# A change to a kernel

A Trainium2 kernel in Tile for eight cores. Each change is traced through the code before it is run; then its result is given, and at the end why.

## The inputs

From the reference program:

~~~python
D_MODEL = 1024
BATCH = 1
SEQ = 1024
DEPTH = 1
N_MIXERS = 3
CHUNK = 64
Q_BLOCK = 128
RMS_EPS = 1e-6
LN_EPS = 1e-5
CONV_WIDTH = D_MODEL
CONV_K = 31
FOX_HEAD_DIM = 64
FOX_HEADS = D_MODEL // FOX_HEAD_DIM
FOX_WIDTH = FOX_HEADS * FOX_HEAD_DIM
SSM_WIDTH = D_MODEL
SSM_GROUP = 16
SSM_GROUPS = SSM_WIDTH // SSM_GROUP
SSM_STATE = 64
DT_MIN = 1e-3
DT_MAX = 1e-1
N_CONV_LAYERS = len(range(0, DEPTH, N_MIXERS))
N_FOX_LAYERS = len(range(1, DEPTH, N_MIXERS))
N_SSM_LAYERS = len(range(2, DEPTH, N_MIXERS))
kernel_name = "interleaved_conv_fox_s5_trunk"
~~~

The reference program's inputs, by name, type and shape, before any split over the cores:

~~~text
x: bfloat16 [1, 1024, 1024]
norm_g: bfloat16 [1, 1024]
a_w_in: bfloat16 [1, 1024, 3072]
a_conv_w: bfloat16 [1, 31, 1024]
a_conv_b: bfloat16 [1, 1024]
a_ln_g: bfloat16 [1, 1024]
a_ln_b: bfloat16 [1, 1024]
a_w_out: bfloat16 [1, 1024, 1024]
b_w_in: bfloat16 [0, 1024, 4112]
b_f_bias: bfloat16 [0, 16]
b_q_norm: bfloat16 [0, 64]
b_k_norm: bfloat16 [0, 64]
b_w_out: bfloat16 [0, 1024, 1024]
c_w_in: bfloat16 [0, 1024, 2048]
c_log_dt: bfloat16 [0, 64]
c_a_re: bfloat16 [0, 64, 64]
c_a_im: bfloat16 [0, 64, 64]
c_b_re: bfloat16 [0, 64, 64, 16]
c_b_im: bfloat16 [0, 64, 64, 16]
c_c_re: bfloat16 [0, 64, 16, 64]
c_c_im: bfloat16 [0, 64, 16, 64]
c_d: bfloat16 [0, 1024]
c_w_glu: bfloat16 [0, 1024, 1024]
c_b_glu: bfloat16 [0, 1024]
c_w_out: bfloat16 [0, 1024, 1024]
~~~

## The kernel

This version passes the check below.

~~~python
from contextlib import ExitStack
import numpy as np
import ml_dtypes
import concourse.bass as bass
from concourse import mybir
from concourse.masks import make_identity
from concourse.libnrt import PhysicalAddress, logical_to_physical_core_id, get_dma_mask_from_physical
BF = mybir.dt.bfloat16
F32 = mybir.dt.float32
ACTF = mybir.ActivationFunctionType
ALU = mybir.AluOpType
ET = mybir.EngineType
SYNC_CLASS = mybir.DependencyClass.Sync
SYNC_REASON = mybir.DependencyReason.DATA
GROUP = [list(range(8))]
AXES = ("core_a", "core_b", "hbm")
D = 1024
KT = 8
TAPS = 31
PIECES = ((0,), (1,), (2,), (3,), (4,), (5,), (6,), (7,))
ND = 5
NT = 4 * TAPS
DEPTH = 6
QUARTERS = (0, 2, 1, 3)
PARTS = (64, 32, 32)
RMS_EPS = 1e-6
LN_EPS = 1e-5
def input_shard_spec():
    return {
        "a_conv_w": (None, None, AXES),
        "a_conv_b": (None, AXES),
    }
def const_table():
    sel = np.zeros((128, 2, 8 * ND), np.float32)
    for g in range(4):
        for tap in range(TAPS):
            for half in range(2):
                j = 30 - tap + g + 4 * half
                if j < 8 * ND:
                    sel[g * TAPS + tap, half, j] = 1.0
    chan = np.zeros((128, 16), np.float32)
    chan[np.arange(128), np.arange(128) % 16] = 1.0
    grp = np.zeros((128, 4), np.float32)
    for g in range(4):
        grp[g * TAPS:(g + 1) * TAPS, g] = 1.0
    rep = np.zeros((128, 128), np.float32)
    for g in range(4):
        rep[np.arange(TAPS), g * TAPS + np.arange(TAPS)] = 1.0
    pad = np.zeros((128, 256 - 148 - 16 * ND), np.float32)
    return np.concatenate([sel.reshape(128, -1), chan, grp, rep, pad], axis=1).astype(ml_dtypes.bfloat16)
def peers(arm):
    node = arm.node_id_4
    me = arm.logical % 8
    base = arm.logical - me
    src = logical_to_physical_core_id(arm.logical, node)
    res = []
    for r in range(8):
        d = logical_to_physical_core_id(base + r, node)
        res.append((PhysicalAddress.from_phys(d, node_id=node), get_dma_mask_from_physical(src, d)))
    return me, res
def near_far(res):
    near = [r for r in range(1, 8) if res[r][1] == 0xffff]
    return near, [r for r in range(1, 8) if r not in near]
def runs(ranks):
    spans = []
    for r in ranks:
        if spans and spans[-1][1] == r:
            spans[-1][1] = r + 1
        else:
            spans.append([r, r + 1])
    return spans
def kernel(tc, ins, outs):
    nc = tc.nc
    out = outs[0][0].rearrange("(s h) k -> s h k", h=8)
    x = ins["x"][0].rearrange("(s h) k -> h s k", h=8)
    w_in = ins["a_w_in"][0].rearrange("(kt k) n -> k kt n", k=128)
    w_out2 = ins["a_w_out"][0].rearrange("(b p h) n -> h p b n", p=128, h=2)
    w_out4 = ins["a_w_out"][0].rearrange("(b p h) n -> h p b n", p=128, h=4)
    PSUM = bass.MemoryType.PSUM
    ctab = nc.inline_tensor(const_table(), name="ctab")
    V, S, P, T = nc.vector, nc.scalar, nc.gpsimd, nc.tensor
    sync = nc.sync
    with ExitStack() as stack:
        p = stack.enter_context(tc.tile_pool(name="s", bufs=1))
        ps = stack.enter_context(tc.tile_pool(name="ps", bufs=1, space=PSUM))
        stack.enter_context(tc.manual_schedule(engines={ET.PE, ET.Activation, ET.DVE, ET.SP, ET.Pool}))
        def bank(i, name, shape, dt=F32):
            return ps.tile(shape, dt, tag=f"b{i}", name=name)
        def sb(name, shape, dt=BF):
            return p.tile(shape, dt, name=name)
        xo = sb("xo", [128, D])
        wab = [sb(f"wab{i}", [128, n, 2, 128]) for i, n in enumerate((4, 2, 2))]
        ws = [sb(f"ws{kt}", [128, 4, 2, 32]) for kt in range(KT)]
        wg = [sb(f"wg{i}", [128, D]) for i in range(KT)]
        wo = sb("wo", [128, 8, D])
        ct = sb("ct", [128, 256])
        par = sb("par", [8, 128])
        cw = sb("cw", [TAPS, 128])
        cbias = sb("cbias", [128, 128])
        lnb = sb("lnb", [128, D])
        row0 = sb("row0", [128, 128])
        lng = sb("lng", [128, D])
        V.memset(lnb[:], 0.0)
        identf = sb("identf", [128, 128], F32)
        make_identity(nc, identf[:])
        ident = sb("ident", [128, 128])
        V.tensor_copy(ident[:], identf[:])
        ident = ident[:]
        V.memset(row0[:], 0.0)
        V.memset(row0[0:1, :], 1.0)
        for arm in tc.SwitchCoreId([ET.SP], n=128):
            me = arm.logical % 8
            for i in range(2):
                sync.dma_start(out=xo[:, 512 * i:512 * i + 512], in_=x[me, :, 512 * i:512 * i + 512])
            for i, (k0, k1) in enumerate(((0, 4), (4, 6), (6, 8))):
                for a in range(2):
                    if (i, a) == (0, 1):
                        sync.dma_start(out=par[:], in_=ins["norm_g"][0].rearrange("(r c) -> r c", r=8))
                    sync.dma_start(out=wab[i][:, :, a, :], in_=w_in[:, k0:k1, a * D + me * 128:a * D + me * 128 + 128])
                if i == 0:
                    sync.dma_start(out=lnb[0:1, :], in_=ins["a_ln_b"][0:1, :])
                    sync.dma_start(out=ct[:], in_=ctab[:, :])
        S.preload_act_table_set("sigmoid_and_others")
        sel = ct[:, 0:16 * ND].rearrange("p (h j) -> p h j", h=2)
        chan = ct[:, 16 * ND:16 + 16 * ND]
        rep = ct[0:TAPS, 20 + 16 * ND:20 + 16 * ND + NT]
        hn = [sb(f"hn{i}", [128, 8, len(q), 128]) for i, q in enumerate(PIECES)]
        rall = sb("rall", [128, 8, 1], F32)
        recv = [sb(f"recv{i}", [128, 8, n]) for i, n in enumerate(PARTS)]
        G = sb("G", [128, 8, D])
        cc = stack.enter_context(tc.collective(replica_groups=GROUP, shared_outs=[t[:] for t in hn + recv + [rall, G]], sems=20))
        P.dma_start(out=cw[:], in_=ins["a_conv_w"][0])
        mhalf = sb("mhalf", [128, 1], F32)
        V.memset(mhalf[:], -0.5)
        uT = [sb(f"uT{o}", [128, 2, 132]) for o in range(4)]
        for o in range(4):
            V.memset(uT[o][:, :, 0:4], 0.0)
        bd = sb("bd", [128, KT, 12, 16])
        V.memset(bd[:, :, 0:4, :], 0.0)
        V.memset(bd[:, :, 8:12, :], 0.0)
        def cols_of(ap, m):
            if m < 4:
                return ap.rearrange("k (b p h) -> k h b p", p=128, h=2)[:, 0, m]
            return ap.rearrange("k (b p h) -> k h b p", p=128, h=4)[:, 1 if m < 6 else 3, m % 2]
        warm = bank(7, "warm", [128, 1, 128])
        def warm_up(n, dst=warm):
            for _ in range(n):
                T.matmul(dst[:, 0, :], lhsT=ident, rhs=ident, start=True, stop=True)
        warm_up(13)
        hnp = [sb(f"hno{i}", [128, n, 128]) for i, n in enumerate((1, 1, 2, 2, 2))]
        hno = [hnp[0][:, 0], hnp[1][:, 0]] + [hnp[kt // 2 + 1][:, kt % 2] for kt in range(2, 8)]
        xT = [bank(t, f"xT{i}", [128, n, 128], BF) for i, (t, n) in enumerate(((0, 1), (1, 1), (2, 2), (3, 2), (5, 2)))]
        for kt in range(KT):
            T.transpose(xT[kt if kt < 2 else kt // 2 + 1][:, 0 if kt < 2 else kt % 2, :], xo[:, kt * 128:(kt + 1) * 128], ident)
            if kt == 3:
                warm_up(1)
        for i in range(5):
            (V.tensor_copy if i % 2 else S.copy)(hnp[i][:], xT[i][:])
        def all_gather(i):
            inc = cc.remote_dma_broadcast_einops(
                hn[i][:].rearrange("k r t s -> k r (t s)"), hno[i],
                remote_sem=cc.sems[i], repeat="R P F -> S P R F")
            cc.wait_inc(cc.sems[i], inc, acquire=[hn[i][:]])
        for i in range(5):
            all_gather(i)
        parT = bank(6, "parT", [128, 8], BF)
        T.transpose(parT[:], par[:], ident[0:8, 0:8])
        prm = sb("prm", [128, 8], F32)
        V.tensor_copy(prm[:], parT[:])
        nt = [bank(4 + i, f"nt{i}", [128, 4, 128]) for i in range(2)]
        def ln_bias(i):
            for m in range(4):
                T.matmul(nt[i][:, m, :], lhsT=cols_of(lnb[:], 4 * i + m), rhs=row0[:], start=(m == 0), stop=False, skip_group_check=True)
        warm_up(3)
        ln_bias(0)
        ss = sb("ss", [128, 2], F32)
        sq = sb("sq", [128, D])
        V.scalar_tensor_tensor(out=sq[:, 512:], in0=xo[:, 512:], scalar=1.0 / D, in1=xo[:, 512:], op0=ALU.mult, op1=ALU.mult,
                               accum_out=ss[:, 1:2])
        def scale_w(kt):
            src = wab[max(kt // 2 - 1, 0)][:, kt if kt < 4 else kt % 2].rearrange("k a (j o) -> k o a j", o=4)
            if kt in (1, 3):
                V.tensor_scalar(out=ws[kt][:], in0=src, scalar1=prm[:, kt:kt + 1], scalar2=None, op0=ALU.mult)
            else:
                S.activation(out=ws[kt][:], in_=src, func=ACTF.Copy, scale=prm[:, kt:kt + 1])
        cwp = bank(6, "cwp", [128, 128])
        T.matmul(cwp[0:NT, :], lhsT=rep, rhs=cw[:], start=True, stop=True)
        cw4 = sb("cw4", [128, 128])
        for kt in range(2):
            scale_w(kt)
        S.copy(cw4[0:NT, :], cwp[0:NT, :])
        for kt in range(2, 4):
            scale_w(kt)
        grp = sb("grp", [128, 4], F32)
        V.tensor_copy(grp[:], ct[:, 16 + 16 * ND:20 + 16 * ND])
        for g in range(4):
            V.tensor_scalar(out=bd[0:NT, :, 4 + g, :].rearrange("p (o b) c -> p o b c", b=2),
                            in0=cw4[0:NT, :].rearrange("p (c b o) -> p o b c", b=2, o=4),
                            scalar1=grp[0:NT, g:g + 1], scalar2=None, op0=ALU.mult)
        S.activation(out=sq[:, 0:512], in_=xo[:, 0:512], func=ACTF.Square, scale=D ** -0.5, accum_out=ss[:, 0:1])
        rs = sb("rs", [128, 1], F32)
        V.tensor_scalar(out=rs[:], in0=ss[:, 0:1], scalar1=ss[:, 1:2], scalar2=RMS_EPS, op0=ALU.add, op1=ALU.add)
        rr = sb("rr", [128, 1], F32)
        P.tensor_tensor(out=rr[:], in0=rs[:], in1=mhalf[:], op=ALU.pow)
        z = [bank(i, f"z{i}", [128, 8, 64]) for i in range(4)]
        def in_proj(i, os=range(4)):
            for t, kt in enumerate(PIECES[i]):
                for o in os:
                    for ph in range(8):
                        T.matmul(z[o][:, ph], lhsT=hn[i][:, ph, t, :], rhs=ws[kt][:, o].rearrange("k a j -> k (a j)"),
                                 start=(kt == 0 and ph == 0), stop=(kt == 7), skip_group_check=True)
        in_proj(0)
        inc = cc.remote_dma_broadcast_einops(rall[:].rearrange("p r o -> p r o"), rr[:], remote_sem=cc.sems[8], repeat="R P F -> S P R F")
        cc.wait_inc(cc.sems[8], inc, acquire=[rall[:]])
        rb = sb("rb", [128, 1])
        V.tensor_copy(rb[:], rr[:])
        for i in range(5, 8):
            all_gather(i)
        in_proj(1)
        tps = bank(6, "tps", [128, KT, 8 * ND])
        for b in range(KT):
            for half in range(2):
                T.matmul(tps[:, b, :], lhsT=bd[0:NT, b, 4 - 4 * half:12 - 4 * half].rearrange("p g c -> p (g c)"),
                         rhs=sel[0:NT, half, :], start=(b + half == 0), stop=(half == 1), skip_group_check=True)
        toep = sb("toep", [128, KT * ND, 8])
        V.tensor_copy(toep[:].rearrange("p a b -> p (a b)"), tps[:].rearrange("p a b -> p (a b)"))
        rqp = bank(7, "rqp", [128, 128])
        T.matmul(rqp[:], lhsT=rb[:].broadcast_to([128, 128]), rhs=ident, start=True, stop=True)
        rqb = sb("rqb", [128, 128])
        S.copy(rqb[:], rqp[:])
        hg = sb("hg", [128, KT, 128])
        def scale_own(kt):
            S.activation(out=hg[:, kt, :], in_=hno[kt], func=ACTF.Copy, scale=prm[:, kt:kt + 1])
        for kt in range(4):
            scale_own(kt)
        for kt in range(4, 8):
            scale_w(kt)
        for kt in range(4, 8):
            scale_own(kt)
        for i in range(2, 5):
            in_proj(i)
        W = [sb(f"W{o}", [128, 2 * ND, 16, 8]) for o in range(4)]
        gx = [sb(f"gx{i}", [128, 2, 128]) for i in range(4)]
        def build(eng, o):
            eng.tensor_tensor(out=W[o][:], in0=toep[:, 10 * o:10 * o + 10, None, :].broadcast_to([128, 10, 16, 8]),
                              in1=chan[:, None, :, None].broadcast_to([128, 10, 16, 8]), op=ALU.mult)
        def gate_rows(i):
            V.tensor_tensor(out=gx[i][:], in0=hg[:, 2 * i:2 * i + 2, :], in1=rqb[:, None, :].broadcast_to([128, 2, 128]), op=ALU.mult)
        build(V, 0)
        for t in [wg[i // 2][:, 512 * (i % 2):512 * (i % 2) + 1] for i in range(DEPTH)]:
            V.tensor_copy(t, W[0][:, 0, 0, 0:1])
        for o in QUARTERS[1:]:
            build(P, o)
        for i in range(2):
            gate_rows(i)
        chain = []
        def load(**kw):
            i = sync.dma_start(**kw)
            if len(chain) >= DEPTH:
                tc.add_manual_dep(i.ins, chain[-DEPTH].ins.name, mybir.DependencyInfo(SYNC_CLASS, SYNC_REASON), reason="few loads in flight")
            chain.append(i)
        def load_gate(i):
            for h in range(2):
                load(out=wg[i][:, 512 * h:512 * h + 512], in_=w_in[:, i, 2 * D + 512 * h:2 * D + 512 * h + 512])
        for i in range(KT - 1):
            load_gate(i)
            if i == 2:
                load(out=cbias[:], in_=ins["a_conv_b"][0:1, :].broadcast_to([128, 128]))
        load(out=lng[:], in_=ins["a_ln_g"][0:1, :].broadcast_to([128, D]))
        zr = [sb(f"zr{o}", [128, 8, 64]) for o in range(4)]
        th = [sb(f"th{o}", [128, 8, 32]) for o in range(4)]
        u = [sb(f"u{o}", [128, 8, 32]) for o in range(4)]
        send = [sb(f"send{i}", [128, 8, n]) for i, n in enumerate(PARTS)]
        sgT = [sb(f"sgT{i}", [128, n // 16, 128]) for i, n in enumerate(PARTS)]
        st = sb("st", [128, 3, 6], F32)
        mv = sb("mv", [128, 2], F32)
        y = [sb(f"y{n}", [128, 256]) for n in range(4)]
        def send_cols(i):
            inc = cc.remote_dma_broadcast_einops(recv[i][:], send[i][:], remote_sem=cc.sems[9 + i], rearrange="R P S F -> S P R F")
            cc.wait_inc(cc.sems[9 + i], inc, acquire=[recv[i][:]])
        zg = [bank(6, "zg0", [128, 4, 128]), bank(7, "zg1", [128, 2, 128])]
        first = (0, 4, 6)
        def gate(kt, ms):
            for m in ms:
                i = max(m // 2 - 1, 0)
                T.matmul(zg[i][:, m - first[i], :], lhsT=cols_of(wg[kt][:], m), rhs=gx[kt // 2][:, kt % 2],
                         start=(kt == 0 and m in first), stop=(kt == KT - 1), skip_group_check=True)
        def z_scale(o):
            V.tensor_tensor(out=zr[o][:], in0=z[o][:], in1=rall[:].broadcast_to([128, 8, 64]), op=ALU.mult)
            S.activation(out=th[o][:], in_=zr[o][:, :, 32:], func=ACTF.Sigmoid)
        def glu(o):
            V.tensor_tensor(out=u[o][:], in0=th[o][:], in1=zr[o][:, :, 0:32], op=ALU.mult)
        cvp = [None] * 4
        def u_transpose(o):
            cvp[o] = bank(o, f"cv{o}", [128, 4, 128])
            pt = cvp[o][:, 2:4]
            for b in range(2):
                T.matmul(pt[:, b, :], lhsT=u[o][:].rearrange("p h (c b) -> p (h c) b", b=2)[:, :, b], rhs=ident,
                         start=(b == 0), stop=True, skip_group_check=True)
            S.copy(uT[o][:, :, 4:], pt)
        cv = [None] * 4
        def conv(o):
            cv[o] = cvp[o][:, 0:2].rearrange("p b (c h) -> p b c h", h=8)
            for b in range(2):
                for d in range(ND):
                    T.matmul(cv[o][:, b].rearrange("p c h -> p (c h)"), lhsT=uT[o][:, b, 4 - d:132 - d],
                             rhs=W[o][:, b * ND + d].rearrange("p c h -> p (c h)"),
                             start=(b == 0 and d == 0), stop=(d == ND - 1), skip_group_check=True)
        def conv_out(o):
            if o % 2 == 0:
                dst = send[0][:].rearrange("p h (c b t) -> p t h c b", b=2, t=2)[:, o // 2]
            else:
                dst = send[1 + o // 2][:].rearrange("p h (c b) -> p h c b", b=2)
            return V.tensor_tensor(out=dst, in0=cv[o].rearrange("p b c h -> p h c b"),
                            in1=cbias[:].rearrange("p (c b o) -> p o c b", b=2, o=4)[:, o, None].broadcast_to([128, 8, 16, 2]), op=ALU.add)
        a, b, c, d = QUARTERS
        for o in (a, b, c):
            for i in (5, 6, 7):
                in_proj(i, [o])
            z_scale(o)
            if o == b:
                glu(a)
        in_proj(5, [d])
        u_transpose(a)
        in_proj(6, [d])
        in_proj(7, [d])
        glu(b)
        u_transpose(b)
        z_scale(d)
        conv(a)
        glu(c)
        u_transpose(c)
        conv(b)
        conv_out(a)
        glu(d)
        u_transpose(d)
        conv_out(b)
        send_cols(0)
        for i in range(2, 4):
            gate_rows(i)
        conv(c)
        mark = conv_out(c)
        send_cols(1)
        conv(d)
        conv_out(d)
        send_cols(2)
        S.preload_act_table_set("silu_and_others")
        chain[-DEPTH] = mark
        load_gate(KT - 1)
        late = []
        for n in range(4):
            cols = slice(n * 256, (n + 1) * 256)
            for m, src in ((0, w_out2[0, :, 0:2]), (2, w_out2[0, :, 2:4]), (4, w_out4[1]), (6, w_out4[3])):
                kw = dict(out=wo[:, m:m + 2, cols], in_=src[:, :, cols])
                if n == 3 and m > 0:
                    late.append(kw)
                else:
                    load(**kw)
        zg.append(bank(0, "zg2", [128, 2, 128]))
        ln_bias(1)
        for kt in range(6):
            gate(kt, range(6))
        for kt in range(6):
            gate(kt, range(6, 8))
        for i, ms in enumerate((range(4), range(4, 6), range(6, 8))):
            for kt in range(6, KT):
                gate(kt, ms)
            S.activation(out=sgT[i][:], in_=zg[i][:], func=ACTF.Silu)
        for i in range(3):
            V.bn_stats(st[:, i, :], recv[i][:].rearrange("p r c -> p (r c)"))
            if i == 1:
                V.tensor_scalar(out=st[:, 0, 2:3], in0=st[:, 0, 2:3], scalar1=D * LN_EPS, scalar2=None, op0=ALU.add)
        V.bn_aggr(mv[:], st[:].rearrange("p a b -> p (a b)"))
        lr = sb("lr", [128, 1], F32)
        P.tensor_tensor(out=lr[:], in0=mv[:, 1:2], in1=mhalf[:], op=ALU.pow)
        xg = [sb(f"xg{i}", [128, 8 * n]) for i, n in enumerate(PARTS)]
        dl = sb("dl", [128, 128])
        sv = [sb(f"sv{i}", [128, 2, 128]) for i in range(4)]
        vT = [sb(f"vT{i}", [128, 2, 128]) for i in range(4)]
        yp = [[bank(1, "yp0a", [128, 128]), bank(2, "yp0b", [128, 128])]] + [[bank(b, f"yp{n}", [128, 256])] for n, b in ((1, 3), (2, 6), (3, 7))]
        gains = [lng[:].rearrange("p (i h) -> p h i", h=h)[:, o] for h, o in ((2, 0), (4, 1), (4, 3))]
        def out_proj(n):
            w = 256 // len(yp[n])
            for m in range(-1, 8):
                for i, t in enumerate(yp[n]):
                    c = slice(n * 256 + i * w, n * 256 + i * w + w)
                    T.matmul(t[:], lhsT=ident if m < 0 else vT[m // 2][:, m % 2, :], rhs=xo[:, c] if m < 0 else wo[:, m, c],
                             start=(m < 0), stop=(m == 7))
        for i in range(3):
            V.scalar_tensor_tensor(out=xg[i][:], in0=recv[i][:].rearrange("p r c -> p (r c)"), scalar=mv[:, 0:1], in1=gains[i],
                                   op0=ALU.subtract, op1=ALU.mult)
            if i == 0:
                V.tensor_scalar(out=dl[:], in0=ident, scalar1=lr[:], scalar2=None, op0=ALU.mult)
            for b in range(PARTS[i] // 16):
                m = first[i] + b
                T.matmul(nt[m // 4][:, m % 4, :], lhsT=xg[i][:, 128 * b:128 * b + 128], rhs=dl[:], start=False, stop=True, skip_group_check=True)
        for j in range(4):
            S.activation(out=sv[j][:], in_=nt[j // 2][:, 2 * (j % 2):2 * (j % 2) + 2], func=ACTF.Silu)
            V.tensor_tensor(out=vT[j][:], in0=sv[j][:], in1=sgT[max(j - 1, 0)][:, 2 * (j == 1):2 * (j == 1) + 2], op=ALU.mult)
        for n in range(4):
            if n == 3:
                for arm in tc.SwitchCoreId([ET.SP, ET.Activation], n=128):
                    if arm.logical % 8 == 0:
                        S.dma_start(out=out[:, 0, 0:256], in_=y[0][:])
                    for kw in late:
                        i = S.dma_start(**kw)
                        tc.add_manual_dep(i.ins, copied.ins.name, mybir.DependencyInfo(SYNC_CLASS, SYNC_REASON), reason="after the first quarter")
            out_proj(n)
            for i, t in enumerate(yp[n]):
                w = 256 // len(yp[n])
                e = (S.copy if i else V.tensor_copy)(y[n][:, i * w:i * w + w], t[:])
            if n == 0:
                copied = e
        for arm in tc.SwitchCoreId([ET.Pool], n=128):
            me, res = peers(arm)
            dst, mask = res[0]
            near, far = near_far(res)
            for n in range(4):
                if me != 0:
                    cc.remote_dma(G[:, me, n * 256:(n + 1) * 256], y[n][:], remote_sem=cc.sems[(12 if mask == 0xffff else 16) + n],
                                  pid=dst.pnc, routing_id=dst.rid, dma_engine_mask=mask)
                else:
                    for grp_, sem in ((near, 12), (far, 16)):
                        cc.wait_inc(cc.sems[sem + n], sum(bin(res[r][1]).count("1") for r in grp_),
                                    acquire=[G[:, r, n * 256:(n + 1) * 256] for r in grp_])
        for arm in tc.SwitchCoreId([ET.SP, ET.Activation], n=128):
            me, res = peers(arm)
            if me == 0:
                near, far = near_far(res)
                for n in range(1, 4):
                    S.dma_start(out=out[:, 0, n * 256:(n + 1) * 256], in_=y[n][:])
                for kind, n in ((1, 0), (2, 0), (1, 1), (2, 1), (1, 2), (2, 2), (1, 3), (2, 3)):
                    cols = slice(n * 256, (n + 1) * 256)
                    for a, b in runs(near if kind == 1 else far):
                        sync.dma_start(out=out[:, a:b, cols], in_=G[:, a:b, cols])
~~~

## The check

Each version is built for the chip and then run in the instruction-level simulator with its race detector on. The run must end, and the outputs must be finite and agree with the reference within bounds. A version can fail by a data race, a semaphore race, a deadlock, NaN or inf, wrong values, a read of memory that it has not written, or a refusal by the build. The simulator fills memory that was never written with NaN and refuses most reads of bytes that still belong to an earlier tile. Tile gives a tile its slot at its first write; tiles of one tag take their slots in the order in which the code first writes them, while other ready work may be reordered; a deadlock over slots is found when the kernel is built.

## Change 1, to the kernel above

~~~diff
--- before.py
+++ after.py
@@ -262,7 +262,7 @@
         def load_gate(i):
             for h in range(2):
                 load(out=wg[i][:, 512 * h:512 * h + 512], in_=w_in[:, i, 2 * D + 512 * h:2 * D + 512 * h + 512])
-        for i in range(KT - 1):
+        for i in range(KT):
             load_gate(i)
             if i == 2:
                 load(out=cbias[:], in_=ins["a_conv_b"][0:1, :].broadcast_to([128, 128]))
@@ -314,14 +314,18 @@
             return V.tensor_tensor(out=dst, in0=cv[o].rearrange("p b c h -> p h c b"),
                             in1=cbias[:].rearrange("p (c b o) -> p o c b", b=2, o=4)[:, o, None].broadcast_to([128, 8, 16, 2]), op=ALU.add)
         a, b, c, d = QUARTERS
-        for o in (a, b, c):
+        def last_pieces(o):
             for i in (5, 6, 7):
                 in_proj(i, [o])
-            z_scale(o)
-            if o == b:
-                glu(a)
+        last_pieces(a)
+        z_scale(a)
+        last_pieces(b)
+        z_scale(b)
+        glu(a)
+        last_pieces(c)
         in_proj(5, [d])
         u_transpose(a)
+        z_scale(c)
         in_proj(6, [d])
         in_proj(7, [d])
         glu(b)
@@ -329,43 +333,42 @@
         z_scale(d)
         conv(a)
         glu(c)
+        gate(0, range(3))
         u_transpose(c)
         conv(b)
+        glu(d)
         conv_out(a)
-        glu(d)
         u_transpose(d)
         conv_out(b)
         send_cols(0)
         for i in range(2, 4):
             gate_rows(i)
         conv(c)
-        mark = conv_out(c)
+        conv_out(c)
         send_cols(1)
         conv(d)
-        conv_out(d)
+        mark = conv_out(d)
         send_cols(2)
         S.preload_act_table_set("silu_and_others")
         chain[-DEPTH] = mark
-        load_gate(KT - 1)
         late = []
         for n in range(4):
             cols = slice(n * 256, (n + 1) * 256)
             for m, src in ((0, w_out2[0, :, 0:2]), (2, w_out2[0, :, 2:4]), (4, w_out4[1]), (6, w_out4[3])):
                 kw = dict(out=wo[:, m:m + 2, cols], in_=src[:, :, cols])
-                if n == 3 and m > 0:
+                if n == 3 or n == 2 and m > 2:
                     late.append(kw)
                 else:
                     load(**kw)
         zg.append(bank(0, "zg2", [128, 2, 128]))
         ln_bias(1)
-        for kt in range(6):
-            gate(kt, range(6))
-        for kt in range(6):
-            gate(kt, range(6, 8))
-        for i, ms in enumerate((range(4), range(4, 6), range(6, 8))):
-            for kt in range(6, KT):
+        gate(0, range(3, 4))
+        for i, ms in enumerate((range(4), range(4, 6))):
+            for kt in range(i == 0, KT):
                 gate(kt, ms)
             S.activation(out=sgT[i][:], in_=zg[i][:], func=ACTF.Silu)
+        for kt in range(4):
+            gate(kt, range(6, 8))
         for i in range(3):
             V.bn_stats(st[:, i, :], recv[i][:].rearrange("p r c -> p (r c)"))
             if i == 1:
@@ -394,23 +397,28 @@
             for b in range(PARTS[i] // 16):
                 m = first[i] + b
                 T.matmul(nt[m // 4][:, m % 4, :], lhsT=xg[i][:, 128 * b:128 * b + 128], rhs=dl[:], start=False, stop=True, skip_group_check=True)
+            for kt in ((4, 5), (6,), (7,))[i]:
+                gate(kt, range(6, 8))
+        def silu_mul(j):
+            S.activation(out=sv[j][:], in_=nt[j // 2][:, 2 * (j % 2):2 * (j % 2) + 2], func=ACTF.Silu)
+            if j == 3:
+                S.activation(out=sgT[2][:], in_=zg[2][:], func=ACTF.Silu)
+            V.tensor_tensor(out=vT[j][:], in0=sv[j][:], in1=sgT[max(j - 1, 0)][:, 2 * (j == 1):2 * (j == 1) + 2], op=ALU.mult)
         for j in range(4):
-            S.activation(out=sv[j][:], in_=nt[j // 2][:, 2 * (j % 2):2 * (j % 2) + 2], func=ACTF.Silu)
-            V.tensor_tensor(out=vT[j][:], in0=sv[j][:], in1=sgT[max(j - 1, 0)][:, 2 * (j == 1):2 * (j == 1) + 2], op=ALU.mult)
+            silu_mul(j)
         for n in range(4):
-            if n == 3:
-                for arm in tc.SwitchCoreId([ET.SP, ET.Activation], n=128):
-                    if arm.logical % 8 == 0:
-                        S.dma_start(out=out[:, 0, 0:256], in_=y[0][:])
-                    for kw in late:
-                        i = S.dma_start(**kw)
-                        tc.add_manual_dep(i.ins, copied.ins.name, mybir.DependencyInfo(SYNC_CLASS, SYNC_REASON), reason="after the first quarter")
             out_proj(n)
             for i, t in enumerate(yp[n]):
                 w = 256 // len(yp[n])
                 e = (S.copy if i else V.tensor_copy)(y[n][:, i * w:i * w + w], t[:])
             if n == 0:
-                copied = e
+                for arm in tc.SwitchCoreId([ET.SP], n=128):
+                    for kw in late:
+                        if arm.logical % 8 == 0:
+                            load(**kw)
+                        else:
+                            i = sync.dma_start(**kw)
+                            tc.add_manual_dep(i.ins, e.ins.name, mybir.DependencyInfo(SYNC_CLASS, SYNC_REASON), reason="after the first quarter")
         for arm in tc.SwitchCoreId([ET.Pool], n=128):
             me, res = peers(arm)
             dst, mask = res[0]
@@ -427,7 +435,7 @@
             me, res = peers(arm)
             if me == 0:
                 near, far = near_far(res)
-                for n in range(1, 4):
+                for n in range(4):
                     S.dma_start(out=out[:, 0, n * 256:(n + 1) * 256], in_=y[n][:])
                 for kind, n in ((1, 0), (2, 0), (1, 1), (2, 1), (1, 2), (2, 2), (1, 3), (2, 3)):
                     cols = slice(n * 256, (n + 1) * 256)
~~~

### Trace

1. Hunks in order.
 - `for i in range(KT): load_gate(i)`: `wg[7]` joins the early chain on `sync`.
 - `last_pieces`: `z_scale(c)` moves behind `u_transpose(a)`; banks 0 to 3.
 - `gate(0, range(3))` runs early: `zg0`, bank 6. `glu(d)` moves ahead of `conv_out(a)`.
 - `mark` becomes `conv_out(d)`; the late `load_gate(KT - 1)` goes; `late` becomes six loads.
 - Gate loops are regrouped; `m` 6 and 7 (`zg2`, bank 0) are spread among the layer-norm matmuls.
 - `silu_mul` puts `sgT[2]` at `j == 3`.
 - The late loads move from Activation to SP at `n == 0`, with `load` for logical % 8 == 0. The store of `y[0]` moves to the end.

2. Load chain by count. The gate loop makes 16 loads, `cbias` makes 17 and `lng` 18. The first six write `wg[0]` to `wg[2]`, held by the V marker copies through `W[0]`. Load 7 waits for load 1, and so on. `wg[7]` is a tile of its own with `bufs=1`, written by nothing else, and it is now loaded before `gate(7, ...)`. Then `chain[-DEPTH] = mark` replaces entry 12, so the first `wo` load waits for `conv_out(d)` and the second for entry 13, a DMA. `conv_out(d)` needs `cbias` (load 7), already ahead on the SP queue. No cycle arises: nothing before `conv_out(d)` needs `wo`.

3. Does the moved `z_scale(c)` starve anything? PE order is pieces of a, b, c, then `in_proj(5, [d])`, then `u_transpose(a)`. That writes `cv0` in bank 0, whose earlier tile `z0` is last read by the `z_scale(a)` multiply. `u[0]` comes from `glu(a)`, after `z_scale(b)` on V. On S, `uT[0]`'s copy comes before the sigmoid of c; the copy needs only PE work already issued. `glu(c)` still follows `z_scale(c)`, and `u_transpose(c)` takes bank 1 after `z1` has been read by that multiply. This order has a source for every operand.

4. `glu(d)` before `conv_out(a)`: it reads `th[3]` and `zr[3]` from `z_scale(d)`, written before `conv(a)` in the text. S reaches that sigmoid after the copy of `uT[2]`, which waits only for PE and `glu(b)`. V does not wait for itself.

5. Can `gate(0, range(3))` write bank 6 that early? The earlier tile there is `tps`, read only by the copy to `toep`, long done. `gx[0]` comes from `gate_rows(0)` before the loads; `wg[0]` from loads 1 and 2. The function and `zg` are defined above. Only PE order changes, and those loads depend on V work before `z_scale`.

6. Accumulation flags. In `zg0`, `m=0, kt=0` has `start=True`; by the Trainium skill's PSUM page this clears the written bits of the bank over the quadrants written. `m=1, 2` then overwrite because their bits are clear, and `gate(0, range(3, 4))` does so later for `m=3`. Nothing else starts in bank 6 between. For `i=0`, `range(i == 0, KT)` is 1 to 7: seven more per column, total eight, stop at `kt=7`. For `i=1` it is 0 to 7, with start at `m=4`, in bank 7. `zg2`: kt 0 to 3, then 4 and 5, then 6, then 7: eight, start at `m=6, kt=0`. Each term appears once.

7. Interleaving with layer norm. The matmuls to `nt` are in banks 4 and 5 and `zg2` is in bank 0, so no `start` clears the other's bits. `ln_bias(1)` still comes before the `nt[1]` accumulation. `cv0` in bank 0 was read by `conv_out(a)` before `zg2` is first written. `gx[2]` and `gx[3]` are written after `send_cols(0)`, before their gates.

8. Is `sgT[2]` read early? `vT[1]` reads `sgT[0]` columns 2:4, `vT[2]` reads `sgT[1]`, and only `vT[3]` reads `sgT[2]`, whose activation stands before that multiply inside `silu_mul(3)`. All kt of `zg2` are issued on PE before that point. Banks 6 and 7 pass to `yp2` and `yp3` after `sgT[0]` and `sgT[1]` have read them; no tile follows `zg2` in bank 0.

9. Late loads. `n == 3 or n == 2 and m > 2` gives m 4 and 6 of n=2 and four of n=3: six; ten `wo` loads go in the chain, now 28 long. `out_proj(0)` and `out_proj(1)` use only chained loads. At `n == 0` the other cores' loads wait for `e`, the `S.copy` of `yp0b`, which needs no late load. `out_proj(2)` comes after, so no circle. Both kinds of arm write all six slices before they are read.

10. On core 0, `load` drops the wait for `e`. Does the data need it? The slices (m 4 to 7 of columns 512:768, all of 768:1024) have no earlier reader or writer, so only the pacing changes. The first arm's six waits name chain entries 22 to 27, all outside the switch.

11. But `chain` is a Python list shared by all arms. With `n=128`, the arms for logical 8, 16 and so on find `chain[-6]` inside another such arm (for 8, that of logical 0), a DMA that does not run there. Is such a dependency refused or emitted as a wait that never comes? For eight cores with logical 0 to 7, only arm 0 takes the branch, and its waits are sound. How the builder treats a dependency on a sibling arm is not printed, and the Trainium skill does not say. This stays open, with no failure shown for the cores that run.

12. Output. `for n in range(4)` stores all of row 0, replacing the removed early store of `y[0]`; one store per slice, each after its copy. The `G` path and its semaphores 12 to 19 are unchanged. `send[0]` still gets `conv_out` of 0 and 2 before `send_cols(0)`. Sigmoids all precede the silu preload.

13. Weighing. Ordering, flags and banks all check out. The riskiest new access is the late load into `wo`, held on core 0 by `load(**kw)` and elsewhere by the dependency on `e`, with no earlier user of those slices. The residual risk is step 11: a refusal or a hang over the sibling-arm dependency. The forecast is that the version passes.

Verdict before the run: it passes the check (chance of passing: 73 in 100).

### Result

The version deadlocked.

~~~text
concourse.bass_interp.DeadlockException: Deadlock detected!
Core 0, ins I-2260, BassTileSwitchBlock from kernel.py::415 deadlocked waiting for instruction I-2382, InstDMACopy from kernel.py::258 to complete in instruction I-2260
Core 0, ins I-2260, BassTileSwitchBlock from kernel.py::415 deadlocked waiting for instruction I-2552, InstDMACopy from kernel.py::258 to complete in instruction I-2260
Core 0, ins I-2260, BassTileSwitchBlock from concourse/kernels
~~~

## Trying a fix

This is the fault that step 11 left open. Line 415 is the switch, I-2260; I-2382 and I-2552 are its own `load` copies (line 258). From logical 8 on, `chain[-DEPTH]` names a sibling arm's load. Every arm's waits must end on loads outside.

~~~diff
--- before.py
+++ after.py
@@ -414,10 +414,8 @@
             if n == 0:
                 for arm in tc.SwitchCoreId([ET.SP], n=128):
-                    for kw in late:
-                        if arm.logical % 8 == 0:
-                            load(**kw)
-                        else:
-                            i = sync.dma_start(**kw)
-                            tc.add_manual_dep(i.ins, e.ins.name, mybir.DependencyInfo(SYNC_CLASS, SYNC_REASON), reason="after the first quarter")
+                    for k, kw in enumerate(late):
+                        i = sync.dma_start(**kw)
+                        before = chain[k - DEPTH] if arm.logical % 8 == 0 else e
+                        tc.add_manual_dep(i.ins, before.ins.name, mybir.DependencyInfo(SYNC_CLASS, SYNC_REASON), reason="few loads in flight" if before is not e else "after the first quarter")
         for arm in tc.SwitchCoreId([ET.Pool], n=128):
             me, res = peers(arm)
~~~

`late` has six loads and `DEPTH` is 6, so `chain[k - DEPTH]` names entries 22 to 27, all issued before the switch, in every arm with logical % 8 == 0. `chain` no longer grows inside arms, so no wait names a sibling. Core 0 keeps its chained pacing and the others keep `e`. The remaining risk is a second fault in the reordered gates, hidden until now; their flags and banks recount well. Chance of passing: 85 in 100.

The patched version passed the check.

The run confirms that loads tied to entries 22 to 27 let the build finish, with the rest of change 1 in place; the patched version was not run on a chip. The patch cures the fault for the check, adds no order on core 0 and gives up nothing of the change. "Every arm's waits must end on loads outside" is false: outside those with logical % 8 == 0, arms wait for `e`, a copy. No other printed switch calls `load`.

## Why change 1 failed

By the message, the switch is ordered as one instruction, so an edge between two of its arms makes it wait for its own contents. All arms are traced: the 15 arms for logical 8 to 120 in steps of eight each found the six loads of the arm eight before. Before the change, `load` was called only outside switches, and the late loads depended on `copied`, made before theirs.

On a chip. The build stops while the instructions are being ordered, so no program exists and nothing reaches a chip.

The trace in hindsight. Step 11 went wrong. It saw that `chain` is shared and that arm 8 finds arm 0's load, then set this aside because "only arm 0 takes the branch". That reasons about which arm runs, although the dependency is recorded for every arm while the kernel is traced. The printed `n=128`, `chain.append(i)` and `chain[-DEPTH]` show the edge before any run.

Step 10 is right, but its entries 22 to 27 held for arm 0 alone until the patched version gave them to every arm with logical % 8 == 0. Step 9's "no circle" covers only the wait for `e` and misses the edges between arms. Step 13 says that the ordering checks out and forecasts a pass, though it does name step 11 as the residual risk. The counts of 18, 28 and six stand, and no second fault showed.

To carry over. When a helper that keeps a Python list of earlier instructions is called inside a per-core switch, follow the list from arm to arm, for the arms no core will take as well. A manual dependency on an instruction in a sibling arm makes the switch wait for itself.
